# A change to a kernel

A Trainium2 kernel in raw Bass. Each change is traced through the code before it is run; then its result is given, and at the end why.

## The inputs

From the reference program:

~~~python
D_MODEL = 1024
BATCH = 1
SEQ = 256
DEPTH = 1
D_MIX = 2 * D_MODEL
EPS = 1e-6
NEG_INF = -1e30
ATT_WIDTH = D_MIX // 4
ATT_HEAD_DIM = 64
ATT_HEADS = ATT_WIDTH // ATT_HEAD_DIM
MOBA_BLOCK = 256
MOBA_TOPK = 3
MOBA_Q_CHUNK = 32
SSM_WIDTH = D_MIX // 2
SSM_HEAD_DIM = 64
SSM_HEADS = SSM_WIDTH // SSM_HEAD_DIM
SSM_GROUPS = 2
SSM_STATE = 128
SSM_CONV = 4
SSM_CHUNK = 128
SSM_CONV_DIM = SSM_WIDTH + 2 * SSM_GROUPS * SSM_STATE
MLSTM_WIDTH = D_MIX // 4
MLSTM_HEAD_DIM = 128
MLSTM_HEADS = MLSTM_WIDTH // MLSTM_HEAD_DIM
MLSTM_CONV = 4
MLSTM_CHUNK = 128
FFN_HIDDEN = 11 * D_MODEL // 4
FFN_CONV = 3
PROJ_SIZES = (ATT_WIDTH, ATT_WIDTH, ATT_WIDTH,
              SSM_WIDTH, SSM_CONV_DIM, SSM_HEADS,
              2 * MLSTM_WIDTH, MLSTM_WIDTH, MLSTM_WIDTH,
              MLSTM_HEADS, MLSTM_HEADS)
P_IN = sum(PROJ_SIZES)
kernel_name = "hybrid_moba_ssd_mlstm_convglu"
~~~

The reference program's inputs, by name, type and shape:

~~~text
x: float32 [1, 256, 1024]
norm1_w: float32 [1, 1024]
w_in: float32 [1, 1024, 6168]
q_norm_w: float32 [1, 64]
k_norm_w: float32 [1, 64]
ssm_conv_w: float32 [1, 4, 1536]
ssm_conv_b: float32 [1, 1536]
ssm_dt_bias: float32 [1, 16]
ssm_a_log: float32 [1, 16]
ssm_d: float32 [1, 16]
ssm_norm_w: float32 [1, 1024]
mlstm_conv_w: float32 [1, 4, 1024]
mlstm_conv_b: float32 [1, 1024]
mlstm_i_bias: float32 [1, 4]
mlstm_f_bias: float32 [1, 4]
mlstm_norm_w: float32 [1, 512]
w_out: float32 [1, 2048, 1024]
norm2_w: float32 [1, 1024]
ffn_w_up: float32 [1, 1024, 5632]
ffn_conv_w: float32 [1, 3, 2816]
ffn_conv_b: float32 [1, 2816]
ffn_w_down: float32 [1, 2816, 1024]
~~~

## The kernel

This version passes the check below. Parts that the changes do not touch are left out, as marked.

~~~python
from contextlib import ExitStack
import concourse.bass as bass
from concourse import mybir
F32 = mybir.dt.float32
F32R = mybir.dt.float32r
ACT = mybir.ActivationFunctionType
ALU = mybir.AluOpType
AX = mybir.AxisListType
P = 128
EPS = 1e-6
NEG = -1e30
def columns(D, SH):
    AW, SW = D // 2, D
# ... lines 14 to 21 left out
    GC = 512
    groups = [o_xbc, o_xbc + GC, o_xbc + 2 * GC, o_mqk, o_mqk + GC, o_mv, 0, AW, o_mo, 2 * AW, o_z, o_z + GC]
    return groups, o_dt, o_if
OUT_PAIRS = [0, 12, 14, 2, 4, 6, 8, 10]
def build(nc, A, out):
    _, T, D = A["x"].shape
    NT = T // P
    KD = D // P
    AW, DH = D // 2, 64
    AH = AW // DH
    SW = D
    SH, NG = SW // 64, 2
# ... lines 34 to 37 left out
    FJ = FC // 2
    GC = 512
    SCALE_A = DH ** -0.5
    SCALE_M = float(P) ** -0.5
    VA = 132
    assert (T, D, SH, AH, MH) == (256, 1024, 16, 8, 4) and FC % 2 == 0 and FJ % 2 == 1
    GROUPS, _, _ = columns(D, SH)
    NCONV = 5
    G_MV, G_AQ, G_AK, G_MO, G_AV, G_Z = 5, 6, 7, 8, 9, 10
# ... lines 47 to 53 stand in the diff
            return ctx.enter_context(nc.sbuf_tensor(name, shape, dt))
        def sem(name):
            return ctx.enter_context(nc.semaphore(name))
        x_pad = sb("x_pad", [P, NT, D + 1])
        x_sb = x_pad[:, :, 0:D]
        w_b = sb("w_b", [P, KD + NR * 2048])
        wraw = w_b[:, KD:].rearrange("p (r n) -> p r n", r=NR)
        n1 = w_b[:, 0:KD]
        whi = sb("whi", [P, NR, 2048], F32R)
        wlo = sb("wlo", [P, NR, 2048], F32R)
        hT = sb("hT", [P, KD, 2, T], F32R)
# ... lines 65 to 68 left out
        yT = xn[:, :, :].rearrange("p a n -> p (a n)").rearrange("p (c t) -> p c t", c=KD)
        stat = sb("stat", [P, 40])
        par = sb("par", [P, P + 4 * FC + 2 + 4 + KD])
# ... lines 72 to 86 left out
        acc = sb("acc", [P, 2, 2, T])
        junk = acc[:, :, :, :].rearrange("p a b t -> p (a b t)")
        xbcT = sb("xbcT", [P, 12, T])
        qkT = xbcT
        v_att = xbcT[:, 8:12, :].rearrange("p c t -> p (c t)").rearrange("p (c n) -> p c n", c=NT)
        so_b = sb("so_b", [P, 1024])
        so = so_b[:, :].rearrange("p (c n) -> p c n", c=NT)
        seg_b = sb("seg_b", [P, 2048])
        seg = seg_b[:, :].rearrange("p (a h c l) -> p a c h l", a=2, c=NT, h=4)
        w24 = seg_b[:, 2 * P:2 * P + KD * 68].rearrange("p (k n) -> p k n", k=KD)
# ... lines 97 to 109 left out
        EL = xw_b[:, 0:1024].rearrange("p (c l) -> p c l", c=KD)
        Wm_b = sb("Wm_b", [P, NT * MH * VA])
        Wm = Wm_b[:, 0:1024].rearrange("p (h c t) -> p h c t", h=MH, c=NT)
        w24hi, w24lo = (m[:, :, :].rearrange("p c t -> p (c t)")[:, 0:KD * 68].rearrange("p (k n) -> p k n", k=KD)
# ... lines 114 to 127 left out
        pj = [ctx.enter_context(nc.psum_tensor(f"pj{i}", [P, 1024], F32)) for i in range(2)]
        mx = [ctx.enter_context(nc.psum_tensor(f"mx{i}", [P, 1024], F32)) for i in range(2)]
        bank = [mx[0][:, 0:512], mx[0][:, 512:1024], mx[1][:, 0:512], mx[1][:, 512:1024]]
        def turned_home(c):
            return bank[c][:, 0:T] if c < 4 else pj[1][:, (c - 4) * T:(c - 3) * T]
        four_low, four = (m[:, :].rearrange("p (b x) -> p b x", b=2)[:, :, 0:2 * VA]
                          .rearrange("p b (h e) -> p b h e", e=VA)[:, :, :, 0:P + 1] for m in mx)
# ... lines 135 to 143 left out
        p_b3 = p_qn + 2
        p_D = p_b3 + 4
        bias3 = par[:, p_b3:p_b3 + 4]
        names = """x_in0 x_in1 par_in w24_in consts wdma0 wdma1 wdma2 hi_done lo_done lo_pool unit_done
# ... lines 148 to 154 stand in the diff
            qk_sq qk_ms qk_rt qk_rows qkT_ps qk_normed s_ps p_masked p_exp p_scaled pT_ps pT_copied o_ps att_hi att_lo
            yg_ready yg_sq yg_sum yg_ssq yg_ms yg_rt yg_r ssmT_hi ssmT_lo x2_att x2_g0
            x2_ps x2_ready ssq2 ms2 rt2 r2_ready rdiag_ready rbc_ps rbc_ready h2_ps h2_hi h2_lo gscaled
            low_copied summed gbase gtap gconv gact gprod ghi glo tail_added last_ps res_ready out_done""".split()
# ... lines 159 to 161 left out
        ld_rows = nc.dram_tensor("ld_rows", [1, SH * T], F32)
        m_rows_d = nc.dram_tensor("m_rows_d", [1, MH * T], F32)
        block = ctx.enter_context(nc.Block())
        def in_unit(u):
            return A["w_in"][(u - 1) * P:u * P, :]
# ... lines 167 to 172 left out
        def step_unit(i, c):
            return i * 3 + (U_FFN + 2 + c)
        def step_slot(c):
            return (U_FFN + 2 + c) % NR
        def landed(u):
            return 16 * (u // NR + (1 if u % NR else 0))
        def step_landed(i, c):
# ... lines 180 to 187 stand in the diff
            return mx[t][:, at:at + n] if k < 3 else pj[k - 3][:, 0:n]
        def ffn_steps(eng, step):
            step(0, 0, first=True)
            with eng.Fori(0, (FJ - 3) // 2) as m:
# ... lines 192 to 194 left out
        def lo_ready(eng, u):
            if isinstance(u, int) and u == 0:
                eng.wait_ge(s.w0_lo, 4)
            elif isinstance(u, int) and u == 1:
                eng.wait_ge(s.w1_lo, 4)
            elif isinstance(u, int) and u in POOL_UNITS:
                eng.wait_ge(s.lo_pool, POOL_UNITS.index(u) + 1)
            elif isinstance(u, int):
                eng.wait_ge(s.lo_done, u - 1 - sum(v < u for v in POOL_UNITS))
            else:
                eng.wait_ge(s.lo_done, u + (-1 - len(POOL_UNITS)))
# ... lines 206 to 208 left out
        def _(sp):
            def slot_free(u):
                if not isinstance(u, int) or u >= NR:
                    lo_ready(sp, u - NR)
# ... lines 213 to 224 left out
            def spread_el():
                sp.wait_ge(s.st_ps, 1)
                for a in range(2):
                    rows = ld_rows.ap().rearrange("o (c a t) -> o c a t", a=2, t=T)[:, :, a, P:T]
                    sp.dma_start(EL[64 * a:64 * a + 64, :, :], rows.to_broadcast([64, KD, P])).then_inc(s.el_spread, 16)
# ... lines 230 to 233 left out
            sp.dma_start(w_b[:, 0:KD + 512], A["w0a"][:, :]).then_inc(s.w0_in0, 16)
            sp.dma_start(w_b[:, KD + 512:KD + 1024], A["w0b"][:, :]).then_inc(s.w0_in1, 16)
            sp.dma_start(w_b[:, KD + 1024:KD + 2048], A["w0c"][:, :]).then_inc(s.w0_in2, 16)
            sp.dma_start(w24, A["w24"].rearrange("p (k n) -> p k n", k=KD)).then_inc(s.w24_in, 16)
            for u in range(1, U_OUT):
                slot_free(u)
                sp.dma_start(wraw[:, u % NR, :], in_unit(u)).then_inc(wdma[u % NR], 16)
# ... lines 241 to 244 left out
            for i in range(len(OUT_PAIRS)):
                slot_free(U_OUT + i)
                sp.dma_start(wraw[:, (U_OUT + i) % NR, :], out_unit(i)).then_inc(wdma[(U_OUT + i) % NR], 16)
            def load_up(u, slot, j, half):
                slot_free(u)
                sp.dma_start(wraw[:, slot, :], up_unit(j, half)).then_inc(wdma[slot], 16)
            def load_down(u, slot, j):
                slot_free(u)
                sp.dma_start(wraw[:, slot, :], down_unit(j)).then_inc(wdma[slot], 16)
# ... lines 254 to 272 left out
        def _(pool):
# ... lines 274 to 309 left out
            for u in POOL_UNITS:
# ... lines 311 to 317 left out
            for u in POOL_UNITS:
# ... lines 319 to 321 left out
        def _(act):
            def split(u, slot=None, count=None):
                if slot is None:
                    slot, count = u % NR, landed(u)
                act.wait_ge(wdma[slot], count)
                if not isinstance(u, int) or u >= NR:
                    act.wait_ge(s.unit_done, u - NR + 1)
                nc.scalar.copy(whi[:, slot, :], wraw[:, slot, :]).then_inc(s.hi_done, 1)
# ... lines 330 to 344 left out
                        nc.scalar.activation(dst[:, c, :], bank[b][:, i * T:(i + 1) * T], ACT.Copy,
                                             scale=par[:, pcol + c:pcol + c + 1]).then_inc(hi_sem, 1)
            def group_computed(g):
                act.wait_ge(s.unit_done, 2 * g + 2)
# ... lines 349 to 362 stand in the diff
                c = (g - 3 if g >= 3 else g) * 4 + 2 * b
                nc.scalar.activation((mqkT if g >= 3 else xbcT)[:, c:c + 2, :], acc[:, b, :, :], ACT.Silu).then_inc(s.conv_act, 1)
            def rows_softplus():
                nc.scalar.preload_act_table_set("natural_log_exp_and_others")
# ... lines 367 to 372 left out
            def rows_exps():
# ... lines 374 to 377 left out
            def w_exp():
                act.wait_ge(s.mb_spread, 16)
                act.wait_ge(s.cols_ready, 3)
# ... lines 381 to 384 left out
            def bc_copy():
                act.wait_ge(s.bc_ps, 2)
                nc.scalar.copy(cb_b[:, :], bank[0]).then_inc(s.bc_copied, 1)
                nc.scalar.copy(btok[:, :, :].rearrange("p g n -> p (g n)"), bank[1][:, 0:NG * P]).then_inc(s.bc_copied, 1)
            def st_copy():
                act.wait_ge(s.st_ps, 1)
                nc.scalar.copy(st_b[:, :], mx[1][:, :]).then_inc(s.st_copied, 1)
            def el_exp():
                act.wait_ge(s.el_spread, 32)
                nc.scalar.activation(xw_b[:, 0:1024], xw_b[:, 0:1024], ACT.Exp).then_inc(s.el_ready, 1)
# ... lines 395 to 400 left out
            def mv_copy():
                group_computed(G_MV)
                nc.scalar.copy(vaug[:, :, :, 0:P],
                               pj[G_MV % 2][:, :].rearrange("p (c h d) -> p c h d", c=NT, h=MH)).then_inc(s.mv_ready, 1)
            def cst_copy():
                act.wait_ge(s.cst_ps, 1)
                nc.scalar.copy(four_of(Cst), four_low).then_inc(s.cst_copied, 1)
            def nu0_copy():
                act.wait_ge(s.num0_ps, 1)
                nc.scalar.copy(four_of(nu[:, 0, :, :]), four).then_inc(s.nu_part, 1)
            def qk_square(g):
                group_computed(g)
                nc.scalar.activation(qk_rows[:, g - G_AQ, :], pj[g % 2][:, :], ACT.Square).then_inc(s.qk_sq, 1)
# ... lines 414 to 421 left out
            def av_copy():
                group_computed(G_AV)
                nc.scalar.copy(v_att, pj[G_AV % 2][:, :].rearrange("p (c n) -> p c n", c=NT)).then_inc(s.av_ready, 1)
            def mo_evac():
                group_computed(G_MO)
                nc.scalar.activation(so, pj[G_MO % 2][:, :].rearrange("p (c n) -> p c n", c=NT), ACT.Sigmoid).then_inc(s.mo_ready, 1)
# ... lines 428 to 431 left out
            def z_low(i):
                act.wait_ge(s.unit_done, U_Z + i + 1)
                nc.scalar.copy(szT[:, 2 * i:2 * i + 2, :], high(i % 2, 1)).then_inc(s.z_low, 1)
# ... lines 435 to 437 left out
            def p_exp(h):
                act.wait_ge(s.p_masked, h + 1)
                for t, (a, b) in enumerate(((0, P), (P, 384))):
                    nc.scalar.activation(pr[h % 5][:, a:b], pr[h % 5][:, a:b], ACT.Exp, scale=SCALE_A,
                                         bias=sums[:, h, 2 + t:3 + t], accum_out=sums[:, h, 4 + t:5 + t]).then_inc(s.p_exp, 1)
            def pT_copy(h):
# ... lines 444 to 446 left out
                nc.scalar.copy(pT[:, h % 4, :], bank[2][:, 0:384]).then_inc(s.pT_copied, 1)
            def att_hi(r):
                act.wait_ge(s.o_ps, 2 * r + 2)
                nc.scalar.copy(mixT_hi[:, r, :], bank[3][:, 0:T]).then_inc(s.att_hi, 1)
# ... lines 451 to 463 left out
                act.wait_ge(s.yg_ms, 1)
                nc.scalar.activation(stat[:, 20:24], stat[:, 20:24], ACT.Sqrt).then_inc(s.yg_rt, 1)
            jobs, first_jobs = {}, {}
            def at(slot, job, *args):
# ... lines 468 to 481 stand in the diff
            at(12, el_exp)
            at(12, mv_copy)
            at(16, cst_copy)
            at(17, qk_root, 1)
# ... lines 486 to 504 left out
            first_at(22, z_low, 1)
# ... lines 506 to 521 left out
            first_at(25, att_hi, 2)
            first_at(27, att_hi, 3)
            first_at(24, pT_copy, 6)
# ... lines 525 to 530 left out
            def piece_hi(u, k):
# ... lines 532 to 536 left out
                nc.scalar.copy(whi[:, u, cs], wraw[:, u, cs]).then_inc((s.w0_hi, s.w1_hi)[u], 1)
            def h_hi(c):
                act.wait_ge(s.hT_ps, c + 1 if c < 4 else KD)
# ... lines 540 to 563 left out
            nc.scalar.copy(w24hi, w24).then_inc(s.w24_hi, 1)
# ... lines 565 to 594 left out
            def low_copy(i, h):
                act.wait_ge(s.unit_done, up_count(i, h))
                nc.scalar.copy(low[:, h, :, :], high(h, 1)).then_inc(s.low_copied, 1)
# ... lines 598 to 603 left out
            def last_gate(i, b):
                for k in range(2):
# ... lines 606 to 614 left out
                    nc.scalar.activation(glu[:, k, :], acc[:, 0, k, :], ACT.Gelu).then_inc(s.gact, 1)
                    act.wait_ge(s.gprod, i + 1 + k)
                    nc.scalar.copy(gT_hi[:, b, k, :], glu[:, k, :]).then_inc(s.ghi, 1)
            def gate_act(i, first=False):
# ... lines 619 to 621 left out
                nc.scalar.activation(glu, acc[:, 0, :, :], ACT.Gelu).then_inc(s.gact, 1)
            def gate_hi(i, b):
                act.wait_ge(s.gprod, i + 1)
                nc.scalar.copy(gT_hi[:, b, :, :], glu).then_inc(s.ghi, 1)
# ... lines 626 to 644 left out
        def _(dve):
# ... lines 646 to 656 left out
            def split(u, slot=None):
                if isinstance(u, int) and u in POOL_UNITS:
                    return
                if slot is None:
                    slot = u % NR
# ... lines 662 to 664 left out
            def row_norm(ssq, ms, rt, rows, col, before=None):
                for t in range(NT):
# ... lines 667 to 670 left out
                    nc.vector.tensor_scalar(r, stat[:, col + t:col + t + 1], 1.0 / D, EPS, ALU.mult, ALU.add).then_inc(ms, 1)
                    dve.wait_ge(rt, t + 1)
                    link(nc.vector.reciprocal(r, r))
                    nc.vector.tensor_scalar(xn[:, t, :], x_sb[:, t, :], r, None, ALU.mult).then_inc(rows, 1)
# ... lines 675 to 682 left out
            def rows_softplus():
                dve.wait_ge(s.small_ps, 1)
                mark(nc.vector.tensor_scalar(r_u[:, 0, :], bank[0][0:16, 0:T], bias3[0:16, 0:1], None, ALU.add))
                link(nc.vector.tensor_scalar(r_u[:, 1, :], bank[0][32:48, 0:T], -1.0, None, ALU.mult))
                mark(nc.vector.tensor_scalar(r_u[0:4, 1, :], r_u[0:4, 1, :], bias3[0:4, 1:2], None, ALU.subtract))
                link(nc.vector.tensor_scalar(r_li, bank[0][64:68, 0:T], bias3[64:68, 2:3], None, ALU.add))
                nc.vector.scalar_tensor_tensor(out=r_e, in0=r_u, scalar=-1.0, in1=r_u, op0=ALU.mult, op1=ALU.max).then_inc(s.rows_abs, 1)
                dve.wait_ge(s.rows_e, 1)
                nc.vector.tensor_scalar(r_v, r_e, 1.0, None, ALU.add).then_inc(s.rows_v, 1)
# ... lines 692 to 695 left out
                link(nc.vector.scalar_tensor_tensor(out=r_u, in0=r_u, scalar=0.0, in1=r_l, op0=ALU.max, op1=ALU.add))
            def rows_scans():
                dve.wait_ge(s.expa_r, 1)
                link(nc.vector.tensor_scalar(r_dta, r_u[:, 0, :], expa[:, 0:1], -1.0, ALU.mult, ALU.mult))
                for c in range(NT):
                    q = slice(c * P, (c + 1) * P)
                    mark(nc.vector.tensor_tensor_scan(ld[:, q], ones[0:16, :], r_dta[:, q], 0.0, ALU.mult, ALU.add))
# ... lines 703 to 706 left out
                link(nc.vector.tensor_tensor(mstart[:, :], r_cumf[:, P - 1:P], mrow[:, P - 1:P], ALU.add))
                link(nc.vector.tensor_tensor_scan(mrow[:, P:T], ones[0:4, :], r_g[:, P:T], mstart[:, 0:1], ALU.mult, ALU.max))
                nc.vector.tensor_tensor(r_enm, r_cumf, mrow[:, :], ALU.add).then_inc(s.rows_mx, 1)
            def rows_dec():
                dve.wait_ge(s.rows_ex, 3)
                nc.vector.tensor_tensor(r_dec[:, 0:P], r_dec[:, 0:P], r_u[:, 0, 0:P], ALU.mult).then_inc(s.rows_sc, 1)
            def cols_copy():
                dve.wait_ge(s.cols_ps, 1)
# ... lines 715 to 728 stand in the diff
                            ins.then_inc(s.conv_done, 1)
                        else:
                            mark(ins)
                    if back < 3:
# ... lines 733 to 739 stand in the diff
                if c == 0:
                    nc.vector.tensor_tensor(of(xw_b[:, cs]), ps, heads(cols[:, C_DTE + 8 * half:C_DTE + 8 * half + 8], 64), ALU.mult)
                d = C_DT[c] + 8 * half
                nc.vector.tensor_tensor(of(xdt[:, c, cs]), ps, heads(cols[:, d:d + 8], 64), ALU.mult).then_inc(s.xs_done, 1)
            def skip(g):
                dve.wait_ge(s.conv_act, 2 * g + 2)
                for c in range(4 * g, 4 * g + 4):
                    mark(nc.vector.tensor_scalar(yT[:, c, :], xbcT[:, c, :], par[:, p_D + c:p_D + c + 1], None, ALU.mult))
            def inter_evac():
                dve.wait_ge(s.inter_ps, 1)
                dve.wait_ge(s.el_ready, 1)
                for g in range(NG):
                    el = EL[:, 4 * g:4 * g + 4, :]
                    nc.vector.tensor_tensor(el, bank[2 + g].rearrange("p (c l) -> p c l", c=4), el, ALU.mult).then_inc(s.inter_read, 1)
                dve.wait_ge(s.inter_read, NG)
                settled()
                nc.vector.tensor_tensor(yT[:, :, P:T], yT[:, :, P:T], EL, ALU.add).then_inc(s.inter_done, 1)
            def mt(j):
                dve.wait_ge(s.seg_masked, j + 1)
                dve.wait_ge(s.bc_copied, 2)
# ... lines 760 to 762 left out
            def y_add(j):
                dve.wait_ge(s.y_ps, j + 1)
                if j == 0:
                    dve.wait_ge(s.inter_done, 1)
                yv = yT[:, 2 * j:2 * j + 2, :]
                nc.vector.tensor_tensor(yv, yv, y_home[j].rearrange("p (c t) -> p c t", c=2), ALU.add).then_inc(s.y_added, 1)
            def ktok_evac():
                dve.wait_ge(s.kt_ps, 1)
                dve.wait_ge(s.inter_done, 1)
# ... lines 772 to 783 left out
            def nu1_evac():
# ... lines 785 to 787 left out
                nc.vector.tensor_tensor(nv, nv, four, ALU.add).then_inc(s.nu_part, 1)
# ... lines 789 to 797 left out
            def m_ssq(c):
# ... lines 799 to 801 left out
                nc.vector.tensor_scalar(st, st, 1.0 / P, EPS, ALU.mult, ALU.add).then_inc(s.mnorm_ssq, 1)
# ... lines 803 to 810 left out
            def qk_ssq(i):
# ... lines 812 to 814 left out
                nc.vector.tensor_scalar(r, r, 1.0 / DH, EPS, ALU.mult, ALU.add).then_inc(s.qk_ms, 1)
# ... lines 816 to 843 left out
            def z_sum(i):
                dve.wait_ge(s.z_low, i + 1)
                z = szT[:, 2 * i:2 * i + 2, :]
                nc.vector.tensor_tensor(z, high(i % 2, 0), z, ALU.add).then_inc(s.z_sum, 1)
# ... lines 848 to 852 left out
            def y_sum(g):
                dve.wait_ge(s.yg_sq, g + 1)
                q = 4 * g
                link(nc.vector.tensor_tensor(szT[:, q:q + 2, :], szT[:, q:q + 2, :], szT[:, q + 2:q + 4, :], ALU.add))
                nc.vector.tensor_tensor(szT[:, q, :], szT[:, q, :], szT[:, q + 1, :], ALU.add).then_inc(s.yg_sum, 1)
# ... lines 858 to 862 left out
            def y_ms():
                dve.wait_ge(s.yg_ssq, 1)
                nc.vector.tensor_scalar(stat[:, 20:24], bank[0][:, 0:4], 1.0 / GC, EPS, ALU.mult, ALU.add).then_inc(s.yg_ms, 1)
# ... lines 866 to 868 left out
            def add_att():
                dve.wait_ge(s.unit_done, U_OUT + 4)
                for t in range(NT):
                    nc.vector.tensor_tensor(x_sb[:, t, :], x_sb[:, t, :], pj[t][:, :], ALU.add).then_inc(s.x2_att, 1)
            def add_ssm():
                dve.wait_ge(s.unit_done, U_OUT + 6)
                dve.wait_ge(s.yg_r, 1)
                for t in range(NT):
                    dve.wait_ge(s.x2_att, t + 1)
                    nc.vector.scalar_tensor_tensor(out=x_sb[:, t, :], in0=mx[t][:, :], scalar=stat[:, 20 + 2 * t:21 + 2 * t],
                                                   in1=x_sb[:, t, :], op0=ALU.mult, op1=ALU.add).then_inc(s.x2_g0, 1)
            jobs, first_jobs = {}, {}
            def at(slot, job, *args):
                jobs.setdefault(slot, []).append((job, args))
# ... lines 883 to 898 stand in the diff
                    at(16, sw_evac, 1)
                if j == 1:
                    first_at(13, mt, 1)
                else:
# ... lines 903 to 905 left out
                else:
                    first_at(20, y_add, j)
# ... lines 908 to 915 left out
            first_at(18, int1_evac)
# ... lines 917 to 920 left out
            first_at(21, m_rows, 1)
# ... lines 922 to 924 left out
            first_at(22, p_mask, 4)
            first_at(22, p_mask, 5)
            first_at(22, z_sum, 1)
# ... lines 928 to 937 left out
            first_at(27, att_lo, 3)
# ... lines 939 to 994 left out
            def add_mix(half, t):
                if half and t:
                    dve.wait_ge(s.unit_done, U_FFN)
# ... lines 998 to 1001 left out
                nc.vector.scalar_tensor_tensor(out=x_sb[:, t, cs], in0=pj[t][:, cs], scalar=stat[:, 21 + 2 * t:22 + 2 * t],
                                               in1=x_sb[:, t, cs], op0=ALU.mult, op1=ALU.add).then_inc(s.x2_ready, 1)
            def x2_lo(half):
                for c in range(4 * half, 4 * half + 4):
                    dve.wait_ge(s.h2_hi, c + 1)
                    nc.vector.scalar_tensor_tensor(out=hT_lo[:, c, :], in0=home2(c), scalar=par[:, p_n2 + c:p_n2 + c + 1],
                                                   in1=hT_hi[:, c, :].bitcast(F32), op0=ALU.mult, op1=ALU.subtract).then_inc(s.h2_lo, 1)
            def x2_ms():
                dve.wait_ge(s.ssq2, 4)
                link(nc.vector.tensor_tensor(stat[:, 36:38], stat[:, 32:34], stat[:, 34:36], ALU.add))
                nc.vector.tensor_scalar(stat[:, 36:38], stat[:, 36:38], 1.0 / D, EPS, ALU.mult, ALU.add).then_inc(s.ms2, 1)
# ... lines 1013 to 1028 left out
            def halves_sum(i, h):
# ... lines 1030 to 1032 left out
                nc.vector.tensor_tensor(gv[:, h, :, :], low[:, h, :, :], high(h, 0), ALU.add).then_inc(s.summed, 1)
# ... lines 1034 to 1078 left out
            for k in range(2):
# ... lines 1080 to 1085 left out
                for back in (1, 2):
# ... lines 1087 to 1091 left out
                    ins.then_inc((s.gtap, s.gconv)[back - 1], 1)
# ... lines 1093 to 1096 left out
            def add_out(src, k):
                t, at, n = TAIL[k]
                rows = x_sb[:, t, at:at + n]
                return nc.vector.scalar_tensor_tensor(out=rows, in0=src, scalar=stat[:, 38 + t:39 + t], in1=rows, op0=ALU.mult, op1=ALU.add)
            dve.wait_ge(s.unit_done, U_FFN + 3 * FJ - 1)
            nc.vector.scalar_tensor_tensor(out=x_sb[:, 1, 512:1024], in0=mx[1][:, 512:1024], scalar=stat[:, 39:40], in1=x_sb[:, 1, 512:1024],
                                           op0=ALU.mult, op1=ALU.add).then_inc(s.tail_added, 1)
# ... lines 1104 to 1109 left out
        def _(pe):
            def products(ps, a_hi, a_lo, b_hi, b_lo, start, stop, shared=False):
                pe_mm = nc.tensor.matmul
                pe_mm(ps, a_hi, b_hi, start=start, stop=False, skip_group_check=shared)
                pe_mm(ps, a_hi, b_lo, start=False, stop=False, skip_group_check=shared)
                return pe_mm(ps, a_lo, b_hi, start=False, stop=stop, skip_group_check=shared)
            def channels_first(ps, slot, half, turned=None, pieces=None, between=None):
                for k in range(4):
# ... lines 1118 to 1120 left out
                    if turned:
                        pe.wait_ge(turned, kk + 1)
                    if pieces:
                        pe.wait_ge(pieces, k + 1)
                    for c in range(4):
                        w = slice(k * 512 + c * P, k * 512 + (c + 1) * P)
                        ins = products(ps[:, c * T:(c + 1) * T], whi[:, slot, w], wlo[:, slot, w], hT_hi[:, kk, :], hT_lo[:, kk, :],
                                       kk == 0 and c % 2 == 0, kk == KD - 1, shared=True)
                return ins
            def tokens_first(ps, slot, half):
                for k in range(4):
                    kk = half * 4 + k
                    w = slice(k * 512, (k + 1) * 512)
                    for t in range(NT):
                        q = slice(t * P, (t + 1) * P)
# ... lines 1136 to 1148 stand in the diff
                        if k == KD - 1:
                            ins = nc.tensor.matmul(ps, whi[:, slot, w], hT[:, k, :, :], start=False, stop=True, skip_group_check=True)
                return ins
            def rows_times_pair(dst, a_hi, a_lo, slot, first, last, ready=None, z_read=False, ffn=False):
                for k in range(2):
                    if ready:
                        ready(k)
                    for t in range(NT):
# ... lines 1157 to 1159 left out
                        for half in range(2):
                            w = slice(k * 1024 + half * 512, k * 1024 + (half + 1) * 512)
                            ins = products(dst[t][:, half * 512:(half + 1) * 512], a_hi[k][:, q], a_lo[k][:, q],
                                           whi[:, slot, w], wlo[:, slot, w], first and k == 0, last and k == 1 and (not ffn or t == half == 1))
                return ins
            def transpose(dst, src, k=P):
                return nc.tensor.transpose(dst, src, ident[0:k, 0:k])
            def mm(dst, a, b, start=True, stop=True):
                return nc.tensor.matmul(dst, a, b, start=start, stop=stop)
            def turn_rows(rows_sem, ps_sem):
                for t in range(NT):
                    pe.wait_ge(rows_sem, t + 1)
                    for c in range(KD):
# ... lines 1173 to 1186 left out
            def turn_right(t):
                for c in range(4, KD):
# ... lines 1189 to 1191 left out
            def first_unit(ps):
                for k in range(4):
# ... lines 1194 to 1201 left out
                    for c in range(4):
                        nc.tensor.matmul(ps[:, c * T:(c + 1) * T], whi[:, 0, k * 512 + c * P:k * 512 + (c + 1) * P], hT_hi[:, k, :],
                                         start=k == 0 and c % 2 == 0, stop=False, skip_group_check=True)
                    pe.wait_ge(s.w0_lo, k + 1)
                    for c in range(4):
                        nc.tensor.matmul(ps[:, c * T:(c + 1) * T], wlo[:, 0, k * 512 + c * P:k * 512 + (c + 1) * P], hT_hi[:, k, :],
                                         start=False, stop=False, skip_group_check=True)
                    pe.wait_ge(s.lo_T, k + 1)
                    for c in range(4):
                        ins = nc.tensor.matmul(ps[:, c * T:(c + 1) * T], whi[:, 0, k * 512 + c * P:k * 512 + (c + 1) * P], hT_lo[:, k, :],
                                               start=False, stop=False, skip_group_check=True)
                return ins
            def small_proj():
                pe.wait_ge(s.w24_lo, 1)
                pe.wait_ge(s.lo_T, 5)
                for k in range(KD):
                    pe.wait_ge(s.lo_T, k + 1)
                    ins = products(bank[0][0:68, 0:T], w24hi[:, k, :], w24lo[:, k, :],
                                   hT_hi[:, k, :], hT_lo[:, k, :], k == 0, k == KD - 1)
                ins.then_inc(s.small_ps, 1)
            def cols_turn():
                pe.wait_ge(s.rows_sc, 1)
                pe.wait_ge(s.rows_ex, 3)
                lo, hi = slice(0, P), slice(P, T)
                for col, src in ((C_DT[0], r_u[:, 0, lo]), (C_DT[1], r_u[:, 0, hi]), (C_LD[0], ld[:, lo]), (C_LD[1], ld[:, hi]),
                                 (C_DTE, r_dec[:, lo])):
                    transpose(bank[0][:, col:col + 16], src, 16)
                for col, src in ((C_G[0], r_g[:, lo]), (C_G[1], r_g[:, hi]), (C_ENM[0], r_enm[:, lo]), (C_ENM[1], r_enm[:, hi]),
# ... lines 1230 to 1246 stand in the diff
                        k = 2 * g + c
                        ins = mm(bank[0][:, k * P:(k + 1) * P], xbcT[:, 8 + g, q], xbcT[:, 10 + g, q])
                ins.then_inc(s.bc_ps, 1)
                for g in range(NG):
                    ins = transpose(bank[1][:, g * P:(g + 1) * P], xbcT[:, 8 + g, 0:P])
# ... lines 1252 to 1258 stand in the diff
            def inter():
                pe.wait_ge(s.st_copied, 1)
                for g in range(NG):
                    for i in range(4):
                        ins = mm(bank[2 + g][:, i * P:(i + 1) * P], Sst[:, g, i * P:(i + 1) * P], xbcT[:, 10 + g, P:T])
                ins.then_inc(s.inter_ps, 1)
            def y_out(j):
                pe.wait_ge(s.mt_ready, NT * (j + 1))
                if j == 0:
                    pe.wait_ge(s.inter_read, NG)
                elif j == 1:
                    pe.wait_ge(s.bc_copied, 2)
                else:
                    pe.wait_ge(s.nu_part, 2)
                for c in range(NT):
                    for h in range(4):
                        hh = 4 * j + h
                        rows = slice(64 * (h % 2), 64 * (h % 2) + 64)
                        ins = mm(y_home[j][rows, h // 2 * T + c * P:h // 2 * T + (c + 1) * P], xdt[:, c, hh * 64:(hh + 1) * 64],
                                 seg[:, j % 2, c, h, :])
                ins.then_inc(s.y_ps, 1)
            def kt():
                pe.wait_ge(s.conv_act, 10)
                pe.wait_ge(s.bc_copied, 2)
# ... lines 1283 to 1285 left out
            def scores(c):
                if c == 0:
                    pe.wait_ge(s.inter_read, NG)
                    pe.wait_ge(s.conv_act, 10)
# ... lines 1290 to 1295 left out
            def four_mm(lhs, rhs, signal, home=1):
                for h in range(MH):
                    ins = mm(mx[home][:, (h // 2) * 512 + (h % 2) * VA:(h // 2) * 512 + (h % 2) * VA + P + 1], lhs(h), rhs(h))
# ... lines 1299 to 1360 left out
                    for g in range(NG):
                        ins = mm(bank[0][:, 2 * t + g:2 * t + g + 1], szT[:, 4 * g, t * P:(t + 1) * P], ones[:, 0:1])
                ins.then_inc(s.yg_ssq, 1)
            jobs = {}
# ... lines 1365 to 1372 stand in the diff
            at(13, y_out, 0)
            at(13, y_out, 1)
            at(13, kt)
            at(13, scores, 0)
# ... lines 1377 to 1404 left out
            pe.wait_ge(s.consts, 1)
            for _ in range(12):
                mm(bank[3][:, 0:P], ones[:, :], ones[:, :])
            pe.wait_ge(s.consts, 4)
# ... lines 1409 to 1433 stand in the diff
                if 4 <= kc < 12:
                    return hT_hi[:, kc - 4, :], hT_lo[:, kc - 4, :]
                c = kc if kc < 4 else kc - 8
                return mixT_hi[:, c, :], mixT_lo[:, c, :]
            def mix_ready(kc):
                if kc < 4:
                    pe.wait_ge(s.att_lo, kc + 1)
                elif kc < 12:
# ... lines 1442 to 1444 left out
            for i, kc in enumerate(OUT_PAIRS[:-1]):
# ... lines 1446 to 1453 left out
                rows_times_pair(mx if 4 <= i < 6 else pj, [a for a, _ in parts], [b for _, b in parts], u % NR, i in (0, 4, 6), i in (3, 5),
                                lambda k: mix_ready(kc + k), i == 0).then_inc(s.unit_done, 1)
                for job, args in jobs.get(u, []):
                    job(*args)
            def last_pair(half, t):
                kc, u = OUT_PAIRS[-1], U_FFN - 1
                for k in range(2):
                    a_hi, a_lo = mix(kc + k)
                    w = slice(k * 1024 + half * 512, k * 1024 + (half + 1) * 512)
                    ins = products(pj[t][:, half * 512:(half + 1) * 512], a_hi[:, t * P:(t + 1) * P], a_lo[:, t * P:(t + 1) * P],
                                   whi[:, u % NR, w], wlo[:, u % NR, w], False, k == 1)
# ... lines 1465 to 1478 left out
            lo_ready(pe, U_FFN - 1)
# ... lines 1480 to 1483 left out
            last_pair(1, 1).then_inc(s.unit_done, 1)
            def down(i, b, slot, unit, first=False, last=False):
                if first:
                    pe.wait_ge(s.rbc_ready, 1)
                pe.wait_ge(s.glo, i + 1)
                lo_ready(pe, unit)
                rows_times_pair(mx, [gT_hi[:, b, k, :] for k in range(2)], [gT_lo[:, b, k, :] for k in range(2)],
                                slot, first, last, ffn=True).then_inc(s.unit_done, 1)
# ... lines 1492 to 1509 stand in the diff
            b, slot = (FJ - 1) % 2, step_slot(0)
            def tail(k, c):
                t, at, n = TAIL[k]
                q, w = slice(t * P, (t + 1) * P), slice(c * 1024 + at, c * 1024 + at + n)
                return products(tail_home(k), gT_hi[:, b, c, q], gT_lo[:, b, c, q], whi[:, slot, w], wlo[:, slot, w],
# ... lines 1515 to 1525 left out
def laid_out(inputs):
    import numpy as np
    x = np.ascontiguousarray(inputs["x"])
    D = x.shape[2]
    KD = D // P
    SH = inputs["ssm_d"].shape[1]
    groups, o_dt, o_if = columns(D, SH)
    w_in, w_out = np.asarray(inputs["w_in"])[0], np.asarray(inputs["w_out"])[0]
    w_up, w_down = np.asarray(inputs["ffn_w_up"])[0], np.asarray(inputs["ffn_w_down"])[0]
    FH = w_down.shape[0]
    FC = FH // P
    def rows_to_lines(w, k):
        n = w.shape[0] // (k * P)
        return w.reshape(n, k, P, w.shape[1]).transpose(0, 2, 1, 3).reshape(n * P, k * w.shape[1])
    up = [np.concatenate([w_up[:, j * P:(j + 1) * P], w_up[:, FH + j * P:FH + (j + 1) * P]], axis=1) for j in range(FC)]
    w24 = np.zeros((P, KD, 68), np.float32)
    for c, n, o in ((0, SH, o_dt), (32, 4, o_if + 4), (64, 4, o_if)):
        w24[:, :, c:c + n] = w_in[:, o:o + n].reshape(KD, P, n).transpose(1, 0, 2)
    par = np.zeros((P, P + 4 * FC + 2 + 4 + KD), np.float32)
    col = 0
    for name in ("norm1_w", "norm2_w", "ssm_conv_w", "ssm_conv_b", "mlstm_conv_w", "mlstm_conv_b", "mlstm_norm_w", "ssm_norm_w",
                 "ffn_conv_w", "ffn_conv_b"):
        v = np.asarray(inputs[name]).reshape(-1, P)
        par[:, col:col + v.shape[0]] = v.transpose(1, 0)
        col += v.shape[0]
    for name in ("q_norm_w", "k_norm_w"):
        v = np.asarray(inputs[name])[0]
        par[0:64, col], par[64:128, col] = v, v
        col += 1
    for i, (name, r) in enumerate((("ssm_dt_bias", 0), ("mlstm_f_bias", 0), ("mlstm_i_bias", 64), ("ssm_a_log", 0))):
        v = np.asarray(inputs[name])[0]
# ... lines 1557 to 1564 stand in the diff
        "w0b": w_rows[0:P, 512:1024],
        "w0c": w_rows[0:P, 1024:2048],
        "w_in": w_rows[P:],
        "w24": w24.reshape(P, KD * 68),
        "par": par,
        "w_out": np.concatenate([rows_to_lines(w_out[kc * P:(kc + 2) * P, :], 2) for kc in OUT_PAIRS]),
        "w_up": np.concatenate([rows_to_lines(w, KD) for w in up]),
        "w_down": rows_to_lines(w_down, 2),
    }
def kernel(**inputs):
# ... lines 1575 to 1580 left out
    for name, laid in laid_out(inputs).items():
        a = _np.ascontiguousarray(laid)
        arrays[f"in_{name}"] = a
        args[name] = nc.dram_tensor(f"in_{name}", a.shape, _mybir.dt.from_np(a.dtype), kind="ExternalInput").ap()
    shape = inputs["x"].shape
    result = nc.dram_tensor("out_x", shape, _mybir.dt.from_np(_np.dtype("float32")), kind="ExternalOutput").ap()
# ... lines 1587 to 1589 left out
~~~

## The check

Each version is built for the chip and then run in the instruction-level simulator with its race detector on. The run must end, and the outputs must be finite and agree with the reference within bounds. A version can fail by a data race, a semaphore race, a deadlock, NaN or inf, wrong values, a read of memory that it has not written, or a refusal by the build. The simulator fills memory that was never written with NaN and refuses most reads of bytes that still belong to an earlier tile.

## Change 1, to the kernel above

~~~diff
--- before.py
+++ after.py
@@ -47,7 +47,7 @@
     U_Z = 2 * G_Z
     U_OUT = 2 * len(GROUPS)
     U_FFN = U_OUT + len(OUT_PAIRS)
-    POOL_UNITS = (4, 6, 8, 10, 12, U_FFN + 1)
+    POOL_UNITS = (3, 4, 5, 6, 7, 8, 9, 10, 12, U_FFN + 1)
     NR = 3
     with ExitStack() as ctx:
         def sb(name, shape, dt=F32):
@@ -148,7 +148,7 @@
             w0_in0 w0_in1 w0_in2 w0_first w0_hi w0_lo w1_hi w1_lo ssq0_left ssq0_right ssq1_left ssq1_right root_inv diag0 diag1 rt1 xn_first xn_second hT_ps hi_T lo_T w24_hi w24_lo small_ps
             rows_abs rows_e rows_v rows_l expa_r rows_mx rows_kept mb_spread ldb_even ldb_odd rows_ex rows_sc cols_ps cols_ready
             w_exp w_sel vec conv_base conv_done conv_act mv_ready mo_ready av_ready z_low z_sum z_ready
-            xs_ps xs_done bc_ps bc_copied st_ps st_copied el_spread el_ready inter_ps inter_read inter_done
+            conv_low conv_sum xs_ps xs_done bc_ps bc_copied st_ps st_copied el_spread el_ready inter_ps inter_read inter_done
             seg_exp seg_masked mt_ready y_ps y_added
             kt_ps ktok_ready sc_ps sw_ready cst_ps cst_copied num0_ps nu_part int1_ps int1_done num1_ps
             h_ready mnorm_sq mnorm_ssq mnorm_rt ml_rows mlT_ps mlT_hi mlT_lo
@@ -180,8 +180,18 @@
             return i * 16 + landed(U_FFN + 2 + c)
         def up_count(i, h):
             return U_FFN + h + 1 if isinstance(i, int) and i == 0 else i * 3 + (U_FFN + h)
+        def part_of(ps, part):
+            return ps.rearrange("p (j x) -> p j x", j=2)[:, :, part * T:(part + 1) * T]
         def high(h, part):
-            return pj[h][:, :].rearrange("p (j x) -> p j x", j=2)[:, :, part * T:(part + 1) * T]
+            return part_of(pj[h][:, :], part)
+        def conv_home(u):
+            return pj[0] if u in (4, 9) else mx[1] if u in (3, 6, 8) else pj[1]
+        def conv_block(g, b, i):
+            if g == 0:
+                return pj[0][:, (2 * b + i) * T:(2 * b + i + 1) * T]
+            return conv_home(2 * g + b)[:, i * 512:i * 512 + T]
+        def conv_half(u):
+            return so_b[:, u % 2 * 512:(u % 2 + 1) * 512].rearrange("p (j t) -> p j t", j=2)
         TAIL = [(0, 0, 512), (0, 512, 512), (1, 0, 512), (1, 512, 256), (1, 768, 256)]
         def tail_home(k):
             t, at, n = TAIL[k]
@@ -349,14 +359,20 @@
             def conv_params(g, b, i, tap):
                 c = (g - 3 if g >= 3 else g) * 4 + 2 * b + i
                 return (p_mcw + 8 * tap + c, p_mcb + c) if g >= 3 else (p_scw + 12 * tap + c, p_scb + c)
+            def conv_low(u):
+                act.wait_ge(s.unit_done, u + 1)
+                if u >= 4:
+                    act.wait_ge(s.conv_sum, u - 3)
+                nc.scalar.copy(conv_half(u), part_of(conv_home(u), 1)).then_inc(s.conv_low, 1)
             def conv_base(g, b):
-                group_computed(g)
                 if g:
+                    act.wait_ge(s.conv_sum, 2 * g + b - 1)
                     act.wait_ge(s.conv_act, 2 * g + b - 1)
+                else:
+                    group_computed(g)
                 for i in range(2):
                     w, bias = conv_params(g, b, i, 3)
-                    k = 2 * b + i
-                    nc.scalar.activation(acc[:, b, i, :], pj[g % 2][:, k * T:(k + 1) * T], ACT.Identity,
+                    nc.scalar.activation(acc[:, b, i, :], conv_block(g, b, i), ACT.Identity,
                                          bias=par[:, bias:bias + 1], scale=par[:, w:w + 1]).then_inc(s.conv_base, 1)
             def conv_act(g, b):
                 act.wait_ge(s.conv_done, 2 * g + b + 1)
@@ -468,14 +484,20 @@
                 jobs.setdefault(slot, []).append((job, args))
             def first_at(slot, job, *args):
                 first_jobs.setdefault(slot, []).append((job, args))
-            at(0, rows_softplus)
-            for g in range(NCONV):
-                for b in range(2):
-                    at(2 * g + 2, conv_base, g, b)
-            for g in range(NCONV):
-                for b in range(2):
-                    at(2 * g + 3, conv_act, g, b)
-            at(3, rows_exps)
+            at(1, rows_softplus)
+            for b in range(2):
+                at(2, conv_base, 0, b)
+            for u in range(2, 2 * NCONV):
+                first_at(u + 1, conv_low, u)
+                if u == 4:
+                    at(u + 1, rows_exps)
+                at(u + 1, conv_base, u // 2, u % 2)
+                if u == 2:
+                    at(u + 1, conv_act, 0, 0)
+                    at(u + 1, conv_act, 0, 1)
+                else:
+                    at(u + 1, conv_act, (u - 1) // 2, (u - 1) % 2)
+            at(11, conv_act, NCONV - 1, 1)
             at(7, w_exp)
             at(10, bc_copy)
             at(11, st_copy)
@@ -715,14 +737,17 @@
                 nc.vector.tensor_scalar(cols[:, C_LD[0]:C_LD[1] + 16], bank[0][:, C_LD[0]:C_LD[1] + 16], -1.0, None, ALU.mult).then_inc(s.cols_ready, 1)
                 nc.vector.tensor_copy(cols[:, 0:C_LD[0]], bank[0][:, 0:C_LD[0]]).then_inc(s.cols_ready, 1)
                 nc.vector.tensor_copy(cols[:, C_DTE:116], bank[0][:, C_DTE:116]).then_inc(s.cols_ready, 1)
+            def conv_sum(u):
+                dve.wait_ge(s.conv_low, u - 1)
+                hi = part_of(conv_home(u), 0)
+                nc.vector.tensor_tensor(hi, hi, conv_half(u), ALU.add).then_inc(s.conv_sum, 1)
             def conv_taps(g, b):
                 dve.wait_ge(s.conv_base, 4 * g + 2 * b + 2)
                 for back in (1, 2, 3):
                     for i in range(2):
                         c = (g - 3 if g >= 3 else g) * 4 + 2 * b + i
                         w = (p_mcw + 8 * (3 - back) if g >= 3 else p_scw + 12 * (3 - back)) + c
-                        k = 2 * b + i
-                        ins = nc.vector.scalar_tensor_tensor(out=acc[:, b, i, back:T], in0=pj[g % 2][:, k * T:(k + 1) * T - back],
+                        ins = nc.vector.scalar_tensor_tensor(out=acc[:, b, i, back:T], in0=conv_block(g, b, i)[:, 0:T - back],
                                                              scalar=par[:, w:w + 1], in1=acc[:, b, i, back:T],
                                                              op0=ALU.mult, op1=ALU.add)
                         if back == 3 and i == 1:
@@ -733,7 +758,7 @@
                         settled()
             def xs_evac(c, half):
                 dve.wait_ge(s.xs_ps, 2 * c + half + 1)
-                ps = bank[2 * c + half].rearrange("p (h d) -> p h d", h=8)
+                ps = bank[half].rearrange("p (h d) -> p h d", h=8)
                 cs = slice(half * GC, (half + 1) * GC)
                 def of(ap):
                     return ap.rearrange("p (h d) -> p h d", h=8)
@@ -883,16 +908,33 @@
             def first_at(slot, job, *args):
                 first_jobs.setdefault(slot, []).append((job, args))
             at(0, rows_softplus)
-            for g in range(NCONV):
-                for b in range(2):
-                    at(2 * g + 2, conv_taps, g, b)
-            at(2, rows_scans)
-            at(3, rows_dec)
-            at(5, cols_copy)
-            for c in range(NT):
-                for half in range(2):
-                    at(7 + 2 * c, xs_evac, c, half)
-                at(7 + 2 * c, skip, c)
+            at(2, conv_taps, 0, 0)
+            first_at(3, conv_sum, 2)
+            at(3, conv_taps, 0, 1)
+            at(3, conv_taps, 1, 0)
+            first_at(4, conv_sum, 3)
+            at(4, rows_scans)
+            at(4, conv_taps, 1, 1)
+            first_at(5, conv_sum, 4)
+            at(5, rows_dec)
+            at(5, conv_taps, 2, 0)
+            first_at(6, conv_sum, 5)
+            at(6, cols_copy)
+            at(6, conv_taps, 2, 1)
+            first_at(7, conv_sum, 6)
+            at(7, xs_evac, 0, 0)
+            at(7, xs_evac, 0, 1)
+            at(7, conv_taps, 3, 0)
+            at(7, skip, 0)
+            first_at(8, conv_sum, 7)
+            at(8, conv_taps, 3, 1)
+            first_at(9, conv_sum, 8)
+            first_at(9, xs_evac, 1, 0)
+            first_at(9, xs_evac, 1, 1)
+            at(9, conv_taps, 4, 0)
+            at(9, skip, 1)
+            first_at(10, conv_sum, 9)
+            at(10, conv_taps, 4, 1)
             at(12, inter_evac)
             for j in range(4):
                 if j == 2:
@@ -1136,13 +1178,13 @@
                         ins = products(ps[:, t * 512:(t + 1) * 512], hT_hi[:, kk, q], hT_lo[:, kk, q],
                                        whi[:, slot, w], wlo[:, slot, w], kk == 0, kk == KD - 1)
                 return ins
-            def pairs(h, slot, ks, turned=None):
+            def pairs(home, slot, ks, turned=None):
                 for k in ks:
                     if turned:
                         pe.wait_ge(turned, k + 1)
                     for j in range(2):
                         w = slice(k * 256 + j * P, k * 256 + (j + 1) * P)
-                        ps = pj[h][:, j * 512:(j + 1) * 512]
+                        ps = home[:, j * 512:(j + 1) * 512]
                         if k < KD - 1:
                             nc.tensor.matmul(ps, whi[:, slot, w], hT[:, k, :, :], start=k == 0, stop=False, skip_group_check=True)
                         ins = nc.tensor.matmul(ps[:, 0:T], wlo[:, slot, w], hT[:, k, 0, :], start=False, stop=False, skip_group_check=True)
@@ -1230,17 +1272,19 @@
                                  (C_WI, r_wi[:, hi])):
                     ins = transpose(bank[0][:, col:col + 4], src, 4)
                 ins.then_inc(s.cols_ps, 1)
-            def xs_turn():
-                pe.wait_ge(s.conv_act, 4)
-                pe.wait_ge(s.cols_ready, 3)
-                for c in range(NT):
-                    for half in range(2):
-                        for i in range(4):
-                            ins = transpose(bank[2 * c + half][:, i * P:(i + 1) * P], xbcT[:, 4 * half + i, c * P:(c + 1) * P])
-                        ins.then_inc(s.xs_ps, 1)
+            def xs_turn(c):
+                if c == 0:
+                    pe.wait_ge(s.conv_act, 4)
+                    pe.wait_ge(s.cols_ready, 3)
+                else:
+                    pe.wait_ge(s.xs_done, 2)
+                for half in range(2):
+                    for i in range(4):
+                        ins = transpose(bank[half][:, i * P:(i + 1) * P], xbcT[:, 4 * half + i, c * P:(c + 1) * P])
+                    ins.then_inc(s.xs_ps, 1)
             def bc():
                 pe.wait_ge(s.conv_act, 6)
-                pe.wait_ge(s.xs_done, 2)
+                pe.wait_ge(s.xs_done, 4)
                 for g in range(NG):
                     for c in range(NT):
                         q = slice(c * P, (c + 1) * P)
@@ -1252,7 +1296,7 @@
                 ins.then_inc(s.bc_ps, 1)
             def state():
                 pe.wait_ge(s.bc_copied, 2)
-                pe.wait_ge(s.xs_done, 4)
+                pe.wait_ge(s.conv_done, 9)
                 mm(bank[2], btok[:, 0, :], xw_b[:, 0:GC])
                 mm(bank[3][:, 0:3 * P], btok[:, 1, :], xw_b[:, GC:GC + 3 * P])
                 mm(bank[3][:, 3 * P:GC], btok[:, 1, :], xw_b[:, GC + 3 * P:2 * GC]).then_inc(s.st_ps, 1)
@@ -1365,8 +1409,9 @@
             def at(slot, job, *args):
                 jobs.setdefault(slot, []).append((job, args))
             at(0, small_proj)
-            at(4, cols_turn)
-            at(6, xs_turn)
+            at(5, cols_turn)
+            at(6, xs_turn, 0)
+            at(8, xs_turn, 1)
             at(9, bc)
             at(10, state)
             at(11, inter)
@@ -1409,25 +1454,29 @@
             turn_first()
             read_by = [(s.conv_done, 2 * g + 2) for g in range(NCONV)] + [
                 (s.mv_ready, 1), (s.qk_rows, 1), (s.qk_rows, 2), (s.mo_ready, 1), (s.av_ready, 1)]
+            freed = {4: 1, 5: 2, 6: 3, 7: 5, 8: 6, 9: 4}
             for u in range(U_OUT):
                 g, half = divmod(u, 2)
                 if u >= U_Z + NT:
                     pe.wait_ge(s.z_sum, u - U_Z - 1)
                 elif u >= U_Z:
                     pe.wait_ge(*read_by[G_Z - NT + u - U_Z])
-                elif half == 0 and g >= 2:
+                elif u in freed:
+                    pe.wait_ge(s.conv_done, freed[u] + 1)
+                elif half == 0 and g >= NCONV:
                     pe.wait_ge(*read_by[g - 2])
                 if u >= 2:
                     lo_ready(pe, u)
-                kind = channels_first if g < NCONV else tokens_first
                 if u == 0:
                     first_unit(pj[0]).then_inc(s.unit_done, 1)
                 elif u == 1:
                     channels_first(pj[0], u, half, s.lo_T, s.w1_lo).then_inc(s.unit_done, 1)
+                elif u < 2 * NCONV:
+                    pairs(conv_home(u), u % NR, range(KD)).then_inc(s.unit_done, 1)
                 elif u >= U_Z:
-                    pairs(u % 2, u % NR, range(KD)).then_inc(s.unit_done, 1)
+                    pairs(pj[u % 2], u % NR, range(KD)).then_inc(s.unit_done, 1)
                 else:
-                    kind(pj[g % 2], u % NR, half).then_inc(s.unit_done, 1)
+                    tokens_first(pj[g % 2], u % NR, half).then_inc(s.unit_done, 1)
                 for job, args in jobs.get(u, []):
                     job(*args)
             def mix(kc):
@@ -1492,18 +1541,18 @@
             pe.wait_ge(s.x2_ready, 2 * NT - 1)
             lo_ready(pe, U_FFN)
             first, rest = range(KD // 2), range(KD // 2, KD)
-            pairs(0, U_FFN % NR, first, s.h2_lo)
+            pairs(pj[0], U_FFN % NR, first, s.h2_lo)
             x2_turn(1)
             spread_r()
             lo_ready(pe, U_FFN + 1)
-            pairs(1, (U_FFN + 1) % NR, first)
-            pairs(0, U_FFN % NR, rest, s.h2_lo).then_inc(s.unit_done, 1)
-            pairs(1, (U_FFN + 1) % NR, rest).then_inc(s.unit_done, 1)
+            pairs(pj[1], (U_FFN + 1) % NR, first)
+            pairs(pj[0], U_FFN % NR, rest, s.h2_lo).then_inc(s.unit_done, 1)
+            pairs(pj[1], (U_FFN + 1) % NR, rest).then_inc(s.unit_done, 1)
             def step(i, b, first=False, last=False):
                 for h in range(2):
                     pe.wait_ge(s.summed, i * 2 + (h + 1))
                     lo_ready(pe, step_unit(i, h))
-                    pairs(h, step_slot(h), range(KD)).then_inc(s.unit_done, 1)
+                    pairs(pj[h], step_slot(h), range(KD)).then_inc(s.unit_done, 1)
                 down(i, b, step_slot(2), step_unit(i, 2), first=first, last=last)
             ffn_steps(pe, step)
             lo_ready(pe, step_unit(FJ - 1, 0))
@@ -1557,8 +1606,10 @@
         par[r:r + v.shape[0], col + i] = v
     col += 4
     par[:, col:col + KD] = np.repeat(np.asarray(inputs["ssm_d"])[0], D // SH).reshape(KD, P).transpose(1, 0)
-    w_rows = np.concatenate([rows_to_lines(w_in[:, o:o + 512], 4) for o in groups[:-2]]
-                            + [rows_to_lines(w_in[:, o:o + 256], KD) for z in groups[-2:] for o in (z, z + 256)])
+    in_pairs = (1, 2, 3, 4, 10, 11)
+    w_rows = np.concatenate([rows for g, o in enumerate(groups)
+                             for rows in ([rows_to_lines(w_in[:, c:c + 256], KD) for c in (o, o + 256)] if g in in_pairs
+                                          else [rows_to_lines(w_in[:, o:o + 512], 4)])])
     return {
         "x": x,
         "w0a": np.concatenate([np.asarray(inputs["norm1_w"]).reshape(KD, P).transpose(1, 0), w_rows[0:P, 0:512]], axis=1),
~~~

### Trace

1. The diff, hunk by hunk.
- `POOL_UNITS` grows to (3, 4, 5, 6, 7, 8, 9, 10, 12, U_FFN + 1): the Pool queue takes more low-half splits.
- Semaphores `conv_low` and `conv_sum` are added.
- `part_of`, `conv_home`, `conv_block` and `conv_half` are added: PSUM homes pj[0], pj[1], mx[1], and two 512-column halves of `so_b`.
- ACT: new job `conv_low`; `conv_base` gets new waits and a new source.
- The ACT job table is rewritten for slots 1 to 11.
- DVE: new job `conv_sum`; `conv_taps` reads `conv_block`; `xs_evac` reads `bank[half]`.
- The DVE job table is rewritten for slots 2 to 10.
- PE: `pairs` takes a home; `xs_turn` is split by c; the waits of `bc` and `state` change.
- PE table: `cols_turn` moves to slot 5 and `xs_turn` to slots 6 and 8.
- PE unit loop: the `freed` table, with `pairs` for units 2 to 9.
- FFN calls of `pairs` pass pj[0] or pj[1].
- Host: groups 1 to 4 are laid out as 256-column pairs.

2. Low-split counts. `lo_ready` for a unit outside the Pool list waits for `u - 1 - sum(v < u for v in POOL_UNITS)`. Unit 2 gives 1. Unit 11 has eight Pool units below it and gives 2; unit 13 has nine and gives 3. DVE splits 2, 11, 13 in that order, so the counts agree. Unit 3 waits for `lo_pool` 1 and unit 12 for 9. The Pool loop bodies are left out, so their internal waits stay unjudged.

3. Weight layout. Unit u from 2 to 9 belongs to groups 1 to 4, which are in `in_pairs`. `rows_to_lines(w_in[:, c:c + 256], KD)` gives lines of 8 * 256 = 2048, with k at stride 256. `pairs` reads `k * 256 + j * P`, which matches. Units 10 to 19 stay in the 4 * 512 layout for `tokens_first`. Units 20 to 23 stay pairs. The layouts close.

4. PSUM homes. Units 2 to 9 go to pj[1], mx[1], pj[0], pj[1], mx[1], pj[1], mx[1], pj[0]. Does each wait cover the previous owner?
- Unit 4 waits for `conv_done` 2, after units 0 and 1.
- Unit 5 waits for 3, after unit 2.
- Unit 6 waits for 4, after unit 3.
- Unit 7 waits for 6, after unit 5.
- Unit 8 waits for 7, after unit 6.
- Unit 9 waits for 5, after unit 4.
Group 5 in pj[1] waits for `conv_done` 8, after unit 7. Group 6 in pj[0] waits for 10, after unit 9. `state` writes banks 2 and 3 after `conv_done` 9, which covers unit 8. The turned x blocks in pj[1] and mx[1] were consumed before unit 1 finished, because unit 1 waits on `lo_T` through kk = 7. These close.

5. Within one unit, `pairs` puts j in its own bank. Columns 0:T hold hi*hi plus lo*hi, and columns T:512 hold hi*lo. The first matmul for k = 0 covers all 512 columns with start, so the later partial writes accumulate as the Trainium skill describes for written bits. ACT copies columns T:512 after `unit_done` u+1. DVE adds in place after `conv_low` u-1, and ACT reads again after `conv_sum` u-1. No two engines share the bank at once. The in-place add has one PSUM tensor input, with the other in SBUF, so the operands are legal.

6. `conv_half` reuse. `conv_low(4)` waits for `conv_sum` 1, which is the add of unit 2 on the same half. `conv_low(9)` waits for 6, the add of unit 7. `mo_evac` writes `so` later on ACT, after `conv_base(4, 1)` waited for `conv_sum` 8. Other names aliased to `so_b` could only lie in omitted lines.

7. The bank change in `xs_turn`. c = 0 writes banks 0 and 1 after `cols_ready` 3. c = 1 waits for `xs_done` 2, after both c = 0 evacuations. `bc` waits for 4. DVE runs `xs_evac(0, …)` at slot 7 and `xs_evac(1, …)` early in slot 9, and PE turns c = 1 at slot 8. No overlap and no cycle appears here.

8. The ACT job table in order. Slot 2: `conv_base(0, 0)`, `conv_base(0, 1)`. The loop starts with u = 2: `first_at(3, conv_low, 2)`, then `at(u + 1, conv_base, u // 2, u % 2)`, which is `conv_base(1, 0)` in slot 3. Only afterwards come `at(u + 1, conv_act, 0, 0)` and `at(u + 1, conv_act, 0, 1)`, also in slot 3. `jobs.setdefault(slot, []).append(...)` keeps that order.

9. What does `conv_base(1, 0)` wait for? g = 1 takes the branch `act.wait_ge(s.conv_sum, 1)`, met by DVE's `conv_sum(2)` at the head of slot 3. Then comes `act.wait_ge(s.conv_act, 2 * g + b - 1)`, which is `conv_act >= 1`. The only printed increment is in the ACT job `conv_act`: `ACT.Silu).then_inc(s.conv_act, 1)`. Its first call is `conv_act(0, 0)`, which stands behind this wait on the same ACT stream.

10. Could another place have run `conv_act(0, 0)` earlier? Slots 0 to 2 hold `rows_softplus` and the two g = 0 bases. No earlier call of `conv_act` is in the new table. The removed table placed `conv_act(0, b)` in slot 3 and `conv_base(1, b)` in slot 4, so this wait was met by an earlier job. The dispatch loop on ACT is left out. The PE one reads `for job, args in jobs.get(u, [])`, and taking a list in its append order gives the stall.

11. Do later trips share it? u = 3, slot 4: `conv_base(1, 1)` needs `conv_act` 2, and both g = 0 calls are in slot 3. u = 4 needs 3, and `conv_act(1, 0)` is in slot 4. u = 9 needs 8, and `conv_act(3, 1)`, the eighth call, is in slot 9. Only u = 2 has its producer behind it.

12. The effect elsewhere. With ACT stopped in slot 3, DVE's `conv_taps(1, 0)` waits for `conv_base` 6 and sees 4. Unit 5 on PE waits for `conv_done` 3 and sees 2. ACT also stops making high halves, so the weight ring stalls. Nothing outside ACT can raise `conv_act`, so the state is permanent.

13. Weighing. The PSUM ownership, half-buffer reuse, split counts and layout all close in the printed lines. The wait for `conv_act` 1 ahead of its only producer on one in-order stream is met on no schedule. No wrong data is consumed before it. The forecast is a hang in ACT slot 3.

Verdict before the run: it deadlocks (chance of passing: 4 in 100).

### Result

The version deadlocked.

~~~text
DeadlockException: Deadlock detected!
simulate(): machine quiescent with 35 timeline(s) still parked — deadlock:
  core 0 I-1976: parked on SemWait { wait: SyncWait { sync_type: semaphore, id: 154, ant_name: Some("conv_done"), wait_mode: sem_ge_imm, wait_value: Some(3), wait_reg: None }, receive_overhead_ns: 12 }
  core 0 I-237: parked on SemWait { wait: SyncWait { sync_type: semaphore, id: 108, ant_name: Some("hi_done"), wait_mode: sem_ge_imm, wait_value: Some(5), wait_reg: None }, receive_overhead_ns: 35 }
  core 0 I-337: parked on SemWait { wait: SyncWait { sync_type: semaphore, id: 155, ant_name: Some("conv_act"), wait_mode: sem_ge_imm, wait_value: Some(1), wait_reg: None }, receive_overhead_ns: 8 }
[cut]
~~~

## Trying a fix

Steps 8 to 10 found it: I-337, parked on `conv_act` 1, matches `conv_base(1, 0)`, queued in ACT slot 3 ahead of `conv_act(0, 0)`. I-1976, at `conv_done` 3, matches unit 5 behind it. The repair must queue the producer first; the wait protects `acc[:, 0]` and stays.

~~~diff
--- before.py
+++ after.py
@@ -492,9 +492,9 @@
                 if u == 4:
                     at(u + 1, rows_exps)
-                at(u + 1, conv_base, u // 2, u % 2)
                 if u == 2:
                     at(u + 1, conv_act, 0, 0)
                     at(u + 1, conv_act, 0, 1)
-                else:
+                at(u + 1, conv_base, u // 2, u % 2)
+                if u > 2:
                     at(u + 1, conv_act, (u - 1) // 2, (u - 1) % 2)
             at(11, conv_act, NCONV - 1, 1)
~~~

`conv_act(0, 0)` and `conv_act(0, 1)` need `conv_done` 1 and 2. DVE raises these in `conv_taps(0, 0)` and `conv_taps(0, 1)`, both ahead of `conv_taps(1, 0)`, and their `conv_base` count of 4 comes from ACT slot 2. No new cycle appears, and later slots keep their order. The remaining risk is a second fault that the stall hid: a Pool wait in left-out lines, or a name aliased to `so_b` or `mqkT`. Chance of passing: 80 in 100.

The patched version passed the check.

The pass confirms that the job order in ACT slot 3 was the fault; the patched version was not run on a chip. The patch cures it and keeps the `conv_act` wait. One order is stricter than needed: of the two `conv_act` jobs, `conv_base(1, 0)` needs only `conv_act(0, 0)`, yet now also follows `conv_act(0, 1)` and so `conv_done` 2. The risks named in left-out lines were guesses, and none showed.

## Why change 1 failed

The deciding rule comes from the code: a wait whose sole producer comes later on the same in-order stream cannot be met. The Trainium skill's PSUM page calls the ScalarE queue strict FIFO, so a chip would hang too (not run). In the passing kernel `conv_act(0, b)` was in slot 3 and `conv_base(1, b)` in slot 4.

The trace in hindsight. The forecast was right, by the real cause. Steps 8 and 9 decided it, by reading the append order of slot 3 and computing the wait value 1. Step 12's stall of unit 5 agrees with the message.

Step 10 took the left-out ACT dispatch loop to run jobs in append order, and the result bears that out. Step 2 left the Pool loop bodies unjudged, and step 6 left possible aliases of `so_b` in omitted lines. The patch changes only the ACT job order, so the pass of the patched version settles those doubts, and the closings of steps 3 to 7, for the simulator.

To carry over. When a change re-spaces per-engine job tables, list each engine's jobs in the order they are appended within a slot, and check that every wait whose count cannot be reached without that same engine's own increments has those increments earlier in the list, the first loop trip included.
